# A change to a kernel

A Trainium2 kernel in raw Bass. Each change is traced through the code before it is run; then its result is given, and at the end why.

## The inputs

From the reference program:

~~~python
D_MODEL = 1024
BATCH = 1
SEQ = 256
DEPTH = 1
CHUNK = 64
MEM_LEN = 256
CONV_DIM = D_MODEL
CONV_WIDTH = 3
SB_HEADS = 16
SB_HEAD_DIM = 64
SB_DIM = SB_HEADS * SB_HEAD_DIM
SB_BLOCK = 128
X_HEADS = 4
X_HEAD_DIM = 256
X_DIM = X_HEADS * X_HEAD_DIM
N_BRANCH = 3
D_FF = 4 * D_MODEL
EPS = 1e-6
IN_SPLITS = [CONV_DIM, CONV_DIM, CONV_DIM, SB_DIM, SB_DIM, SB_DIM, X_DIM, N_BRANCH * D_MODEL]
IN_COLS = int(sum(IN_SPLITS))
DEPTH_2 = 2
FOX_HEADS = 8
FOX_HEAD_DIM = 64
FOX_WIDTH = FOX_HEADS * FOX_HEAD_DIM
RET_HEADS = 4
RET_HEAD_DIM = 128
RET_WIDTH = RET_HEADS * RET_HEAD_DIM
MIX_WIDTH = FOX_WIDTH + RET_WIDTH
IN_COLS_2 = 3 * FOX_WIDTH + FOX_HEADS + 4 * RET_WIDTH
D_FF_2 = 4 * D_MODEL
Q_BLOCK = 128
RET_CHUNK = 128
ROPE_BASE = 10000.0
LN_EPS = 1e-5
GN_EPS = 1e-5
DEEPNORM_ALPHA = (2 * DEPTH_2) ** 0.25
DEEPNORM_BETA = (8 * DEPTH_2) ** -0.25
_drawn_inputs = setup_inputs
def setup_inputs(seed=0):
    out = dict(first_inputs(seed))
    for name, value in second_inputs(seed + 1).items():
        if name != "x":
            out[name + "_2"] = value
    return out
def setup_inputs(seed=0):
    import zlib
    import numpy as np
    out = dict(_drawn_inputs(seed))
    spreads = {}
    factors = {'g_mix': 2.689,
     'g_mem': 8.0,
     'q_norm_g': 8.0,
     'k_norm_g': 8.0,
     'g_mlp': 3.034,
     'ret_gn_g_2': 8.0}
    for name, (base, spread) in spreads.items():
        noise = np.random.default_rng([zlib.crc32(name.encode()), seed]).standard_normal(out[name].shape)
        drawn = base * np.exp(spread * noise) if base else spread * noise
        out[name] = __import__('jax').numpy.asarray(drawn.astype(out[name].dtype))
    for name, factor in factors.items():
        out[name] = (out[name] * factor).astype(out[name].dtype)
    return out
~~~

## The kernel

This version passes the check below. Parts that the changes do not touch are left out, as marked.

~~~python
import numpy as np
import concourse.bass as bass
from concourse import mybir
from contextlib import ExitStack
F32 = mybir.dt.float32
F32R = mybir.dt.float32r
ALU = mybir.AluOpType
ACT = mybir.ActivationFunctionType
AX = mybir.AxisListType
P = 128
D = 1024
T = 256
KT = D // P
FF = 4 * D
HALF = KT * 256
LAYERS = 2
EPS_RMS, EPS_LN, EPS_GN = 1e-6, 1e-5, 1e-5
ALPHA = (2 * LAYERS) ** 0.25
SV, SQK, CC, CH, CB, MK, MV, XQ = 0, 4, 12, 16, 20, 24, 28, 32
GATED = {"sb": 36, "x": 44, "conv": 52}
# ... lines 21 to 27 stand in the diff
HALVES2 = 50
EVACS1, EVACS2 = 60, 12
FOX_HEADS, RET_HEADS = 8, 4
SB_PAIRS, X_HEADS = 8, 4
G_MIX, G_MEM, G_Q, G_K, CONVW = 0, 8, 16, 18, 20
PARAMS1 = 44
B_F, W_F, PARAMS2 = 0, 1, 65
N_MLP, N_END, N_LN = 0, 1, 2
# ... lines 36 to 45 left out
def build(nc, mem_t, x_t, x, w1, w2, rows1, rows2, rows3, par1, par2, con1, con2, turns, out):
    with ExitStack() as ctx:
        def sb(name, shape, dt=F32):
            return ctx.enter_context(nc.sbuf_tensor(name, shape, dt))
        def sem(name):
            return ctx.enter_context(nc.semaphore(name))
# ... lines 52 to 54 left out
        H_hi, H_lo = sb("H_hi", [P, KT, T], F32R), sb("H_lo", [P, KT, T], F32R)
        R_hi, R_lo = sb("R_hi", [P, KT, T], F32R), sb("R_lo", [P, KT, T], F32R)
        Q_hi, Q_lo = sb("Q_hi", [P, KT, T], F32R), sb("Q_lo", [P, KT, T], F32R)
        B1, B2, B3 = (sb(f"B{i}", [P, KT, T]) for i in (1, 2, 3))
        B4 = sb("B4", [P, KT, T + 2])
        B5, B6, B7 = (sb(f"B{i}", [P, KT, T]) for i in (5, 6, 7))
# ... lines 61 to 63 left out
        sqh = sb("sqh", [P, 2, 512])
        rs = sb("rs", [P, 3, T])
        cst = sb("cst", [P, CONSTS1])
        par = sb("par", [P, PARAMS1])
        lpar = sb("lpar", [P, PARAMS2])
        wf_hi, wf_lo = sb("wf_hi", [P, PARAMS2 - W_F], F32R), sb("wf_lo", [P, PARAMS2 - W_F], F32R)
        small = sb("small", [P, 4, 16])
        ident, gt = cst[:, C_ID:C_ID + P], cst[:, C_GT:C_GT + P]
        le_one = cst[:, C_LE:C_LE + 2 * P]
        le, ones = cst[:, C_LE:C_LE + P], cst[:, C_ONE:C_ONE + P]
# ... lines 74 to 78 left out
        kx, qx = B6, B7
# ... lines 80 to 84 left out
        X = B2[:, :, :].rearrange("p a t -> p (a t)").rearrange("p (m n) -> p m n", m=2)
# ... lines 86 to 118 left out
        gps = ctx.enter_context(nc.psum_tensor("gps", [P, 4, 512], F32))
        aps = ctx.enter_context(nc.psum_tensor("aps", [P, 4, 512], F32))
        raw_loaded = [sem("raw_loaded0"), sem("raw_loaded1")]
        x_piece = [sem(f"x_piece{i}") for i in range(4)]
        w_piece = [sem(f"w_piece{i}") for i in range(8)]
        names = """qk_scaled front_g front_hi front_lo vs_var vs_log vs_scale mem_loaded x_loaded par_loaded cst_loaded con_loaded lpar_loaded out_stored
            hi_ready lo_ready gemm_done evac act_step dve_step pads
            nsq nsum nvar nlog nrow nt nhi nlo resid acc_ready sqsum rows_loaded gn_row_loaded
            t_sq t_var t_log t_z t_tr
# ... lines 128 to 134 stand in the diff
            f_sp f_decay f_out f_in0 f_in1 fx_s fx_l fx_max fx_e fx_p fx_t fx_pt fx_o fx_ohi fx_oe
# ... lines 136 to 141 stand in the diff
            return gps[:, ((1, 2), (3, 0))[m][cp], :]
        def chunk(buf, m, j):
            return buf[:, m, 512 * j:512 * (j + 1)]
        def turned(m, j):
            return aps[:, 2 * m + j, :]
# ... lines 147 to 150 left out
        def up_bank(par_, a):
            return gps[:, (2 * par_ + a + 1) % 4, :]
# ... lines 153 to 171 left out
        def _(sp):
# ... lines 173 to 176 left out
            sp.dma_start(par[:, :], par1).then_inc(s["par_loaded"], 16)
# ... lines 178 to 188 left out
            sp.dma_start(B7[:, :, :], mem_t.rearrange("(k p) t -> p k t", p=P)).then_inc(s["mem_loaded"], 16)
# ... lines 190 to 194 left out
            sp.wait_ge(s["sb_z"], SB_PAIRS)
# ... lines 196 to 202 left out
            sp.wait_ge(s["cx_s"], X_HEADS)
            sp.dma_start(g_mlp, rows1[0:1, :].to_broadcast([P, D])).then_inc(s["rows_loaded"], 16)
# ... lines 205 to 247 left out
        def _(act):
# ... lines 249 to 258 left out
            def bank(l, ringsize=3):
                return gps[:, l % ringsize, :]
            def two(ap):
                return ap.rearrange("p (a t) -> p a t", a=2)
            def evac(dst, src, done, scale=1.0):
                act.wait_ge(s["gemm_done"], done)
                act.activation(dst, src, ACT.Copy, scale=scale).then_inc(s["evac"], 1)
            def rsqrt_start(v, tmp, r0, done):
                st.mark(act.activation(tmp, v, ACT.Ln))
                st.settle()
                act.activation(r0, tmp, ACT.Exp, scale=-0.5).then_inc(done, 1)
            def squares(src, sq, q0, q1, done):
                act.activation(sq[:, 2 * q0:2 * q1, 0:T], src[:, 2 * q0:2 * q1, :], ACT.Square)\
                   .then_inc(done, 1)
# ... lines 273 to 275 left out
            def rms_hi(i, q, nbuf, hi):
                act.wait_ge(s["nt"], i * 4 + (q + 1))
                act.activation(hi[:, 2 * q:2 * q + 2, :], nbuf[:, 2 * q:2 * q + 2, 0:T], ACT.Copy)\
                   .then_inc(s["nhi"], 1)
            def turn_hi(n, i, hi):
                m, j = i // 2, i % 2
                act.wait_ge(s["t_tr"], 4 * n + i + 1)
                act.activation(operand(hi, m, j), four(turned(m, j)), ACT.Copy)\
                   .then_inc(s["nhi"], 1)
# ... lines 285 to 290 left out
            def mlp_norm():
                def squared(m, j):
                    act.wait_ge(s["resid"], 2 * m + j + 1)
                    act.activation(dump[:, j, :], chunk(X, m, j), ACT.Square, scale=1.0 / 32,
                                   accum_out=stats[:, m, 20 + j:21 + j]).then_inc(s["t_sq"], 1)
# ... lines 296 to 361 left out
            def sb_out(i):
                act.wait_ge(s["sb_o"], i + 1)
                act.activation(Q_hi[:, i, :], gps[:, 3, 0:T], ACT.Copy).then_inc(s["sb_ohi"], 1)
            def sb_softplus(i):
# ... lines 366 to 369 left out
                st.mark(act.activation(b, aps[:, 0:2, 0:384], ACT.Abs))
                st.settle()
                st.mark(act.activation(b, b, ACT.Exp, scale=-1.0))
                st.settle()
                act.activation(b, b, ACT.Ln, bias=one_col).then_inc(s["sb_sp"], 1)
            def sb_exp(i):
                act.wait_ge(s["sb_arg"], i + 1)
# ... lines 377 to 391 stand in the diff
                   .then_inc(s["cx_oe"], 1)
            def cx_copy(h):
                act.wait_ge(s["cx_t"], h + 1)
                if h >= 1:
                    act.wait_ge(s["cx_o"], h)
                act.activation(xpt, aps[:, 3, :], ACT.Copy).then_inc(s["cx_pt"], 1)
            def cx_exp(h):
# ... lines 399 to 401 left out
                for t in range(2):
                    act.activation(xp[:, t, :], aps[:, h % 2, t * T:(t + 1) * T], ACT.Exp,
                                   bias=small[:, 1, 2 * h + t:2 * h + t + 1], scale=1.0 / 16,
                                   accum_out=small[:, 2, 2 * h + t:2 * h + t + 1]).then_inc(s["cx_exp"], 1)
# ... lines 406 to 415 left out
            def values_out(j):
                for m in range(2):
                    act.wait_ge(s["gemm_done"], 2 * j + 2)
                    act.activation(chunk(vs, m, j), bank(2 * j + m), ACT.Identity,
                                   scale=small[:, 3, 2 + m:3 + m]).then_inc(s["evac"], 1)
# ... lines 421 to 442 left out
            for h in range(SQK, FFN1):
                ps = bank(h)
                if h < SQK + 2:
                    act.wait_ge(s["qk_scaled"], h - SQK + 1)
                    act.sem_inc(s["evac"], 1)
                elif h < CC:
                    i = (h - SQK) // 2
                    if h % 2 == 0:
                        evac(qs[:, 2 * i:2 * i + 2, :], two(ps), h + 1, scale=0.125)
                    else:
                        evac(ks[:, 2 * i:2 * i + 2, :], two(ps), h + 1)
                elif h < CH:
                    i = h - CC
                    evac(u[:, 2 * i:2 * i + 2, 2:T + 2], two(ps), h + 1)
                elif h < MK:
                    if staged_n >= 2:
                        act.wait_ge(s["staged_free"], staged_n - 1)
# ... lines 460 to 467 stand in the diff
                            evac(chunk(vx, m, (h - MV) // 2), bank(h - 1 + m), h + 1)
                elif h < WO1:
                    if (h - 36) % 4 == 1:
                        for m in range(2):
                            act.wait_ge(s["gemm_done"], h + 1)
                            act.wait_ge(s["staged_free"], staged_n + m - 1)
                            act.activation(gate[:, m, :], bank(h - 1 + m), ACT.Sigmoid).then_inc(s["evac"], 1)
                    elif (h - 36) % 4 == 3:
                        for m in range(2):
                            act.wait_ge(s["staged_free"], staged_n - 1)
                            evac(staged[:, m, :], bank(h - 1 + m), h + 1)
# ... lines 479 to 487 left out
                if h == MEM0:
                    act.wait_ge(s["mem_loaded"], 16)
                    for a in range(2):
                        squares(B7, B5, 2 * a, 2 * a + 2, s["nsq"])
                if h == MEM0 + 2:
                    rms_start(1)
                if SB0 <= h <= SB0 + 18 and h % 2 == 0:
# ... lines 495 to 497 left out
                    if t < SB_PAIRS:
                        sb_softplus(t)
                    if 1 <= t <= SB_PAIRS:
                        sb_exp(t - 1)
                if h + 4 < FFN1 + 2:
# ... lines 503 to 521 stand in the diff
                    cx_copy(h - x0 - 1)
                if x0 <= h < x0 + X_HEADS:
# ... lines 524 to 529 stand in the diff
            mlp_norm()
            act.wait_ge(s["staged_free"], staged_n)
            ffn(0, FFN1, 0)
            for i in range(4):
                turn_hi(N_END, i, H_hi)
            for a in range(2):
                split(HALVES1, LFQ + a)
            for ly in range(LAYERS):
# ... lines 538 to 547 left out
                def fox_out(c):
                    act.wait_ge(s["fx_o"], ly * 4 + c + 1)
                    act.activation(Q_hi[:, c, :], gps[:, 3, 0:T], ACT.Copy).then_inc(s["fx_ohi"], 1)
                def fox_copy(c):
                    act.wait_ge(s["fx_t"], ly * 4 + c + 1)
                    act.activation(fpt, aps[:, 2:4, 0:384], ACT.Copy).then_inc(s["fx_pt"], 1)
# ... lines 554 to 566 left out
                for l in range(LWO):
                    ps = bank(l + 2)
                    done = h0 + (l + 1)
# ... lines 570 to 578 left out
                    elif l == LRG + 1:
                        for m in range(2):
                            act.wait_ge(s["gemm_done"], done)
                            act.activation(rsig[:, m, :], bank(LRG + 2 + m), ACT.Sigmoid).then_inc(s["rg_sig"], 1)
# ... lines 583 to 605 left out
                for m in range(2):
# ... lines 607 to 610 left out
                    act.activation(gs[:, 36:40], gs[:, 52:56], ACT.Exp, scale=-0.5).then_inc(s["gn_log"], 1)
                for m in range(2):
                    gs = gn_stats[:, m, :]
                    act.wait_ge(s["gn_r"], ly * 2 + m + 1)
                    for h in range(RET_HEADS):
                        c = slice(h * P, (h + 1) * P)
                        ins = act.activation(ro[:, m, c], retention_out(m)[:, c], ACT.Identity,
                                             scale=gs[:, 44 + h:45 + h], bias=gs[:, 48 + h:49 + h])
# ... lines 619 to 633 left out
        def _(dve):
# ... lines 635 to 638 left out
                                  w_hi[:, ring(l), :].bitcast(F32), ALU.subtract)\
                   .then_inc(s["lo_ready"], 1)
            def split_gates(n):
                dve.wait_ge(s["wf_hi_ready"], n + 1)
                dve.tensor_tensor(wf_lo[:, :], lpar[:, W_F:PARAMS2], wf_hi[:, :].bitcast(F32), ALU.subtract)\
# ... lines 644 to 656 stand in the diff
                st.mark(dve.tensor_tensor(a, a, r0, ALU.mult))
                st.settle()
                ins = dve.scalar_tensor_tensor(r, a, 1.5, r0, ALU.add, ALU.mult)
                if done is None:
                    st.mark(ins)
                    st.settle()
                else:
                    ins.then_inc(done, 1)
            def square_sums(squared):
                dve.wait_ge(s["nsq"], squared)
                st.mark(dve.tensor_tensor(B5[:, 0:4, :], B5[:, 0:4, :], B5[:, 4:8, :], ALU.add))
# ... lines 668 to 684 left out
            def rms_lo(i, q, nbuf, hi, lo):
                dve.wait_ge(s["nhi"], i * 4 + (q + 1))
                dve.tensor_tensor(lo[:, 2 * q:2 * q + 2, :], nbuf[:, 2 * q:2 * q + 2, 0:T],
                                  hi[:, 2 * q:2 * q + 2, :].bitcast(F32), ALU.subtract)\
                   .then_inc(s["nlo"], 1)
            def rows(r, n):
                return rs[:, r, :].unsqueeze(1).to_broadcast([P, n, T])
            def root(i, m):
                v, r0, a, r = (stats[:, m, c:c + 1] for c in (14, 15, 16, 17))
                dve.wait_ge(s["t_log"], 2 * i + m + 1)
                newton(v, r0, a, r, None)
            def turn_lo(n, i, hi, lo):
                m, j = i // 2, i % 2
                dve.wait_ge(s["nhi"], 4 * (n + 2) + i + 1)
                dve.tensor_tensor(operand(lo, m, j), four(turned(m, j)),
                                  operand(hi, m, j).bitcast(F32), ALU.subtract)\
                   .then_inc(s["nlo"], 1)
# ... lines 702 to 713 left out
            def mlp_norm(last):
# ... lines 715 to 717 left out
                def rooted(m):
                    dve.wait_ge(s["t_sq"], 2 * m + 2)
                    st.settle()
                    dve.tensor_scalar(stats[:, m, 14:15], stats[:, m, 20:21], stats[:, m, 21:22],
                                      EPS_RMS, ALU.add, ALU.add).then_inc(s["t_var"], 1)
# ... lines 723 to 740 left out
            def layer_norm(n, out, hi, lo, last, amid=None):
# ... lines 742 to 753 left out
                def finished(m, j):
                    t = chunk(X, m, j)
                    dve.scalar_tensor_tensor(t, t, stats[:, m, 17:18], b_row[:, 512 * j:512 * (j + 1)],
                                             ALU.mult, ALU.add).then_inc(s["t_z"], 1)
# ... lines 758 to 834 left out
            def mask_diagonals(b, done):
# ... lines 836 to 838 left out
                ins.then_inc(done, 1)
            def sb_out(i):
                dve.wait_ge(s["sb_ohi"], i + 1)
                dve.tensor_tensor(Q_lo[:, i, :], gps[:, 3, 0:T], Q_hi[:, i, :].bitcast(F32),
                                  ALU.subtract).then_inc(s["sb_olo"], 1)
            def sb_parts(i):
# ... lines 845 to 848 left out
                st.mark(dve.scalar_tensor_tensor(soft[:, :, :], z, 0.0, b, ALU.max, ALU.add))
                st.settle()
                mask_diagonals(soft, s["sb_soft"])
                dve.scalar_tensor_tensor(b, z, 0.0, b, ALU.min, ALU.subtract).then_inc(s["sb_lb"], 1)
            def sb_arg(i):
                b = spb[:, i % 2, :, :]
                dve.wait_ge(s["sb_t"], i + 1)
                dve.wait_ge(s["sb_lb"], i + 1)
                dve.tensor_tensor(b, b, aps[:, 2:4, 0:384], ALU.subtract).then_inc(s["sb_arg"], 1)
# ... lines 858 to 878 stand in the diff
                                          AX.X, ALU.max))
                st.settle()
                dve.tensor_scalar(small[:, 1, 2 * h:2 * h + 2], small[:, 0, 2 * h:2 * h + 2],
                                  -1.0 / 16, None, ALU.mult).then_inc(s["cx_max"], 1)
            def cx_scale(h):
                dve.wait_ge(s["cx_exp"], 2 * h + 2)
                st.mark(dve.reciprocal(small[:, 3, 2 * h:2 * h + 2], small[:, 2, 2 * h:2 * h + 2]))
                st.settle()
                for t in range(2):
                    ins = dve.tensor_scalar(xp[:, t, :], xp[:, t, :],
                                            small[:, 3, 2 * h + t:2 * h + t + 1], None, ALU.mult)
# ... lines 890 to 915 left out
            def scaled_half(i):
                dst, factor = ((qs, 0.125), (ks, 1.0))[i]
                h = SQK + i
                dve.wait_ge(s["gemm_done"], h + 1)
                dve.scalar_tensor_tensor(dst[:, 0:2, :], two(gps[:, h % 3, :]), factor, rows(2, 2),
                                         ALU.mult, ALU.mult).then_inc(s["qk_scaled"], 1)
# ... lines 922 to 937 left out
            dve.wait_ge(s["nlo"], 4)
            dve.memset(u[:, :, 0:2], 0.0).then_inc(s["pads"], 1)
            staged_n = 0
            for h in range(SQK, FFN1):
# ... lines 942 to 951 left out
                if CH <= h < MK:
                    dve.wait_ge(s["evac"], h + 1)
# ... lines 954 to 956 left out
                    if h < CB:
                        t = u[:, 2 * i:2 * i + 2, 2:T + 2]
                        dve.wait_ge(s["pads"], 1)
                        dve.tensor_tensor(t, t, sg, ALU.mult).then_inc(s["staged_free"], 1)
# ... lines 961 to 971 left out
                    else:
                        t = y[:, 2 * i:2 * i + 2, :]
                        dve.tensor_tensor(t, t, sg, ALU.mult).then_inc(s["staged_free"], 1)
                elif 36 <= h < WO1 and (h - 36) % 4 == 3:
                    for m in range(2):
                        dve.wait_ge(s["evac"], h + m)
# ... lines 978 to 980 left out
                        if h < GATED["x"]:
                            dve.tensor_tensor(t, sg, gg, ALU.mult).then_inc(s["staged_free"], 1)
                        else:
                            st.mark(dve.tensor_tensor(sg, sg, gg, ALU.mult))
                            st.settle()
                            dve.tensor_tensor(t, t, sg, ALU.add).then_inc(s["staged_free"], 1)
# ... lines 987 to 1001 left out
                if MEM0 + 2 <= h < MEM0 + 6:
                    q = h - MEM0 - 2
                    rms_tile(q, B7, B5, g_mem)
                    if q:
# ... lines 1006 to 1015 stand in the diff
                    dve.wait_ge(s["cv_hi"], i + 1)
# ... lines 1017 to 1023 stand in the diff
                if h == GATED["x"] - 1:
                    for i in range(4):
                        dve.wait_ge(s["ox_hi"], i + 1)
                        dve.tensor_tensor(Q_lo[:, 2 * i:2 * i + 2, :], ox[:, 2 * i:2 * i + 2, :],
                                          Q_hi[:, 2 * i:2 * i + 2, :].bitcast(F32), ALU.subtract)\
# ... lines 1029 to 1034 stand in the diff
            def ended(m, j):
                sum_done(N_END, m, j, HALVES1)
                residual(m, j, acc(m, j), None)
            ended(0, 0)
            ended(0, 1)
            ended(1, 0)
            turn_lo(N_END, 0, H_hi, H_lo)
            ended(1, 1)
            for i in range(1, 4):
                turn_lo(N_END, i, H_hi, H_lo)
# ... lines 1045 to 1047 left out
            for ly in range(LAYERS):
# ... lines 1049 to 1052 left out
                def fox_decays():
# ... lines 1054 to 1056 left out
                    dve.tensor_tensor_scan(decays, one_col[0:FOX_HEADS, :].to_broadcast([FOX_HEADS, T]),
                                           gate_tmp, 0.0, ALU.mult, ALU.subtract).then_inc(s["f_decay"], 1)
                def fox_max(c):
# ... lines 1060 to 1064 left out
                    heads = slice(2 * c, 2 * c + 2)
# ... lines 1066 to 1073 left out
                    dve.tensor_tensor(diagonal, diagonal, block_mask, ALU.add).then_inc(s["fx_l"], 1)
# ... lines 1075 to 1081 left out
                def fox_scale(c):
# ... lines 1083 to 1088 left out
                    dve.tensor_tensor(fl[:, :, 128:384], fl[:, :, 128:384], second.to_broadcast([P, 2, T]),
                                      ALU.mult).then_inc(s["fx_p"], 1)
# ... lines 1091 to 1094 left out
                def rotate(u):
                    x = turning[:, u, :].rearrange("p (h d j) -> p h d j", h=4, d=2)
                    dve.wait_ge(s["evac"], e0 + evac_count((LRQ if u < 2 else LRK) + u % 2))
# ... lines 1098 to 1106 left out
                    dve.tensor_tensor(x, x, rott, ALU.add).then_inc(s["rt_x"], 1)
# ... lines 1108 to 1146 left out
                def gn_moments(m):
# ... lines 1148 to 1157 left out
                    dve.tensor_scalar(gs[:, 32:36], gs[:, 25:32:2], EPS_GN, None, ALU.add).then_inc(s["gn_v"], 1)
# ... lines 1159 to 1165 left out
                def gn_gated(m):
                    dve.wait_ge(s["gn_n"], ly * 2 + m + 1)
                    dve.tensor_tensor(ro[:, m, :], ro[:, m, :], rg[:, m, :], ALU.mult).then_inc(s["gn_y"], 1)
# ... lines 1169 to 1199 left out
        def _(pe):
# ... lines 1201 to 1220 left out
            def rows_first(h0, l, bank_, op_hi, op_lo, split_count=None):
                pe.wait_ge(s["lo_ready"], h0 + (l + 1))
                if split_count is not None:
                    ins = rows_part(l, bank_, op_hi, op_lo, range(2), range(KT), split_count)
                else:
                    for nt in range(2):
                        ins = rows_part(l, bank_, op_hi, op_lo, (nt,), range(KT))
                ins.then_inc(s["gemm_done"], 1)
# ... lines 1229 to 1248 left out
            def tokens_half(h0, l, g, banks, op_hi, op_lo, second_free=None, freed="evac"):
                pe.wait_ge(s["lo_ready"], h0 + (l + 1))
                tokens_part(l, gps[:, banks[0], :], 0, g, op_hi, op_lo, start=(g == 0), stop=(g == 1))
                if second_free is not None:
                    pe.wait_ge(s[freed], second_free)
                tokens_part(l, gps[:, banks[1], :], 1, g, op_hi, op_lo, start=(g == 0), stop=(g == 1))\
                    .then_inc(s["gemm_done"], 1)
            def turn(n, i, src, ready, count):
                pe.wait_ge(ready, count + i + 1)
# ... lines 1258 to 1268 left out
            def tokens_after_norm(h0, l, n, banks, op_hi, op_lo, src, ready, count):
                for m in range(2):
                    for g in range(2):
# ... lines 1272 to 1274 left out
                        ins = tokens_part(l + g, banks[m], m, g, op_hi, op_lo, start=(g == 0),
                                          stop=(g == 1), hi_ready=(s["nhi"], c), lo_ready=(s["nlo"], c),
                                          between=(n, i + 1, src, ready, count) if i < 3 else None)
# ... lines 1278 to 1284 left out
            def ffn(h0, l0, n, src, ready, count, after):
# ... lines 1286 to 1297 left out
                def last_down(l, par_, uu):
                    pe.wait_ge(s["hidden"], uu)
                    for m in range(2):
                        for a in range(2):
                            pe.wait_ge(s["lo_ready"], h0 + (l + a + 1))
                            ins = tokens_part(l + a, acc(m, a), m, par_, Q_hi, Q_lo, stop=True,
                                              between=after if m and a else None)
# ... lines 1305 to 1323 left out
            def sb_scores(i):
                if i >= 1:
                    pe.wait_ge(s["sb_lb"], i)
# ... lines 1327 to 1332 left out
            def sb_between(i):
# ... lines 1334 to 1336 left out
                for hh in range(2):
                    pe.matmul(aps[:, 2 + hh, 0:384], gt, soft[:, hh, :], start=True, stop=False)
                    ins = pe.matmul(aps[:, 2 + hh, 128:256], ones, soft[:, hh, 256:384],
                                    start=False, stop=True)
                ins.then_inc(s["sb_t"], 1)
            def sb_values(i):
                pe.wait_ge(s["sb_a"], i + 1)
                if i >= 1:
                    pe.wait_ge(s["sb_olo"], i)
                for hh in range(2):
                    c = (2 * i + hh) * 64
                    a = spb[:, i % 2, hh, :]
                    out = gps[64 * hh:64 * hh + 64, 3, :]
                    pe.matmul(out[:, 0:256], vs[:, 0, c:c + 64], a[:, 0:256], start=True, stop=False)
# ... lines 1351 to 1368 stand in the diff
                    for j in range(2):
                        ins = pe.matmul(aps[:, h % 2, t * T:(t + 1) * T],
                                        qx[:, 2 * h + j, t * P:(t + 1) * P], kx[:, 2 * h + j, :],
                                        start=(j == 0), stop=(j == 1))
# ... lines 1373 to 1378 stand in the diff
                    for t in range(2):
                        ins = pe.transpose(aps[:, 3, m * T + t * P:m * T + (t + 1) * P],
                                           xp[:, t, m * P:(m + 1) * P], ident)
                ins.then_inc(s["cx_t"], 1)
            def cx_values(h):
                pe.wait_ge(s["cx_pt"], h + 1)
                if h >= 1:
                    pe.wait_ge(s["cx_oe"], h)
# ... lines 1387 to 1409 left out
            for m in range(2):
                for j in range(2):
                    pe.matmul(aps[:, 2, m:m + 1], B5[:, j, m * P:(m + 1) * P], one_col,
                              start=(m == 0 and j == 0), stop=(j == 1), skip_group_check=True)
            sum_tiles(B5, (0, 1), aps[:, 3, 0:T], True, True).then_inc(s["nsum"], 1)
            for h in range(2, FFN1):
                if 3 <= h < WO1:
                    pe.wait_ge(s["evac"], h - 2)
                if h < SQK:
                    tokens_half(0, h, h % 2, (2, 0), Q_hi, Q_lo, 1 if h == 2 else None)
                elif h < SQK + 2:
# ... lines 1421 to 1433 stand in the diff
                    second_free = h - 1 if g == 0 else None
                    if (h - 36) % 4 < 2:
                        tokens_half(0, h, g, banks, H_hi, H_lo, second_free)
                    elif h < GATED["conv"]:
                        if h == GATED["sb"] + 2:
                            pe.wait_ge(s["sb_olo"], SB_PAIRS)
# ... lines 1440 to 1443 left out
                        tokens_half(0, h, g, banks, Q_hi, Q_lo, second_free)
# ... lines 1445 to 1461 left out
                elif h == WO1 + 2:
                    for m in range(2):
                        for a in range(2):
                            pe.wait_ge(s["lo_ready"], h + a + 1)
                            ins = tokens_part(h + a, acc(m, a), m, 1, Q_hi, Q_lo, stop=True,
                                              hi_ready=(s["mg_hi"], m + 3), lo_ready=(s["mg_lo"], m + 3),
                                              between=(N_MLP, 0, scaled, s["t_z"], 0) if m and a else None)
                            ins.then_inc(s["acc_ready" if m == 0 else "gemm_done"], 1)
                if h == MEM0 + 2:
                    pe.wait_ge(s["nrow"], 1)
                    pe.wait_ge(s["sqsum"], 2)
                    sum_tiles(B5, (0, 1), aps[:, 3, 0:T], True, True).then_inc(s["nsum"], 1)
                if SB0 <= h <= SB0 + 18 and h % 2 == 0:
# ... lines 1475 to 1477 left out
                    if t < SB_PAIRS:
                        if t % 2 == 0:
                            pe.wait_ge(s["evac"], SQK + t + 2)
                        if t == 0:
                            pe.wait_ge(s["nrow"], 2)
# ... lines 1483 to 1491 stand in the diff
                    cx_transpose(h - x0 - 1)
                if x0 <= h < x0 + X_HEADS:
                    cx_scores(h - x0)
            pe.wait_ge(s["evac"], EVACS1)
            ffn(0, FFN1, 0, scaled, s["t_z"], 0, (N_END, 0, X, s["resid"], 4))
            pe.wait_ge(s["con_loaded"], 16)
            for ly in range(LAYERS):
# ... lines 1499 to 1556 left out
                def w_out():
                    def half_ready(l):
                        pe.wait_ge(s["lo_ready"], h0 + (l + 1))
                    def free(l):
                        pe.wait_ge(s["evac"], e0 + evac_count(l))
# ... lines 1562 to 1579 left out
                    for m in range(2):
                        for a in range(2):
                            half_ready(LWO + 2 + a)
                            ins = tokens_part(p + LWO + 2 + a, wo_acc(m, a), m, 1, Q_hi, Q_lo, stop=True,
                                              hi_ready=(s["gn_hi"], ly * 2 + m + 1),
                                              lo_ready=(s["gn_lo"], ly * 2 + m + 1),
                                              between=(N_LN + 2 * ly, 0, X, s["t_z"], 4 * (1 + 2 * ly))
# ... lines 1587 to 1589 left out
                for l in range(LWO):
                    if l > LFQ and (l in (LFK, LFQ2, LFK2) or l % 2 == 0):
                        pe.wait_ge(s["evac"], e0 + evac_count(l - 3))
# ... lines 1593 to 1624 left out
                    if 4 <= l <= 10 and l % 2 == 0:
                        if l in (4, 8):
                            pe.wait_ge(s["evac"], e0 + evac_count(l - 1))
# ... lines 1628 to 1671 left out
def kernel(**inputs):
# ... lines 1673 to 1675 left out
    def halves(w):
        j = w.shape[1] // 256
        return w.reshape(KT, P, j, 256).transpose(2, 1, 0, 3).reshape(j, P, HALF)
    def deep_halves(w):
        j = w.shape[0] // 512
        return w.reshape(j, 4, P, w.shape[1] // 512, 512).transpose(0, 3, 2, 1, 4).reshape(-1, P, HALF)
    def value_halves(w):
        return np.concatenate([deep_halves(w[:, c:c + 512]) for c in range(0, w.shape[1], 512)])
    def mlp_order(up, down):
        u, d = halves(up), deep_halves(down)
        parts = [value_halves(up[:, 0:512]), u[2:4], d[0:2]]
        for j in range(2, 8):
            parts += [u[2 * j:2 * j + 2], d[2 * j - 2:2 * j]]
        return parts + [d[14:16]]
# ... lines 1690 to 1701 stand in the diff
    w2 = []
    for ly in range(LAYERS):
        w = a["w_in_2"][ly]
        fq, fk = halves(w[:, 0:512]), halves(w[:, 512:1024])
        w2.append(np.concatenate(
            [value_halves(w[:, 1024:1536]), fq[0:1], fk[0:1], value_halves(w[:, 1544:2056]), fq[1:2], fk[1:2],
             value_halves(w[:, 2056:2568]), value_halves(w[:, 3080:3592]), value_halves(w[:, 2568:3080]),
             deep_halves(a["w_out_2"][ly])]
            + mlp_order(a["w_ff1_2"][ly], a["w_ff2_2"][ly])))
    w2 = np.concatenate(w2)
# ... lines 1712 to 1733 left out
~~~

## The check

Each version is built for the chip and then run in the instruction-level simulator with its race detector on. The run must end, and the outputs must be finite and agree with the reference within bounds. A version can fail by a data race, a semaphore race, a deadlock, NaN or inf, wrong values, a read of memory that it has not written, or a refusal by the build. The simulator fills memory that was never written with NaN and refuses most reads of bytes that still belong to an earlier tile.

## Change 1, to the kernel above

~~~diff
--- before.py
+++ after.py
@@ -21,7 +21,7 @@
 WO1 = 60
 MEM0 = 6
 SB0 = 10
-HN0 = 29
+CV0, X0 = 32, 37
 FFN1 = 64
 HALVES1 = 96
 LFV, LFQ, LFK, LRQ, LFQ2, LFK2, LRK, LRG, LRV, LWO, LFFN = 0, 2, 3, 4, 6, 7, 8, 10, 12, 14, 18
@@ -128,7 +128,7 @@
             up_tr
             staged_free conv_y cv_hi cv_lo
             sb_z sb_sp sb_soft sb_lb sb_t sb_arg sb_e sb_a sb_o sb_ohi sb_olo
-            hsq hn_sum hn_var hn_log hn_row hn_norm
+            hd_sq hd_var hd_log hd_r hd_z hd_tr hd_out
             cx_s cx_max cx_exp cx_p cx_t cx_pt cx_o cx_oe ox_hi ox_lo
             mg mg_tr mg_hi mg_lo ffn_relu ffn_sq ffn_hi hidden
             wf_hi_ready wf_lo_ready f_mm f_gate
@@ -136,6 +136,12 @@
             rt_x rt_tr rt_c rg_sig rg_t rn_s rn_m rn_o gn_v gn_log gn_r gn_n gn_y gn_tr gn_hi gn_lo""".split()
         s = {n: sem(n) for n in names}
         block = ctx.enter_context(nc.Block())
+        heads_ends = (MK + 1, MK + 3, XQ + 1, XQ + 3)
+        heads = sqh
+        hd_sum, hd_v, hd_tmp, hd_r0 = (small[:, i, 8:12] for i in range(4))
+        hd_a, hd_r = small[:, 2, 12:16], small[:, 3, 12:16]
+        def heads_bank(n, j):
+            return aps[:, j if n < 3 else 2 + j, :]
         def acc(m, cp):
             return aps[:, 2 * m + cp, :]
         def wo_acc(m, cp):
@@ -377,15 +383,16 @@
                 b = spb[:, i % 2, :, :]
                 act.activation(b, b, ACT.Exp).then_inc(s["sb_e"], 1)
             def head_squares(n):
-                i = n % 4
-                act.wait_ge(s["evac"], (MK + n if n < 4 else XQ + n - 4) + 1)
-                if n >= 2:
-                    act.wait_ge(s["hn_sum"], n - 1)
-                act.activation(two(sqh[:, n % 2, :]), (kx if n < 4 else qx)[:, 2 * i:2 * i + 2, :],
-                               ACT.Square).then_inc(s["hsq"], 1)
-            def head_rsqrt(n):
-                act.wait_ge(s["hn_var"], n + 1)
-                rsqrt_start(rs[:, 2, :], rs[:, 0, :], rs[:, 1, :], s["hn_log"])
+                act.wait_ge(s["evac"], heads_ends[n] + 1)
+                for m in range(2):
+                    for a in range(2):
+                        c = 2 * m + a
+                        ins = act.activation(B7[:, 4 + c, :], heads[:, m, a * T:(a + 1) * T], ACT.Square,
+                                             accum_out=hd_sum[:, c:c + 1])
+                ins.then_inc(s["hd_sq"], 1)
+            def head_log(n):
+                act.wait_ge(s["hd_var"], n + 1)
+                rsqrt_start(hd_v, hd_tmp, hd_r0, s["hd_log"])
             def cx_out(h):
                 act.wait_ge(s["cx_o"], h + 1)
                 act.activation(ox[:, 2 * h:2 * h + 2, :], two(aps[:, 2, :]), ACT.Copy)\
@@ -460,8 +467,12 @@
                     evac(staged[:, staged_n % 2, :], ps, h + 1)
                     staged_n += 1
                 elif h < MV or XQ <= h < XQ + 4:
-                    i = h - (MK if h < MV else XQ)
-                    evac((kx if h < MV else qx)[:, 2 * i:2 * i + 2, :], two(ps), h + 1)
+                    if h in heads_ends:
+                        n = heads_ends.index(h)
+                        act.wait_ge(s["hd_tr"], n)
+                        for m in range(2):
+                            evac(heads[:, m, :], bank(h - 1 + m), h + 1)
+                        head_squares(n)
                 elif h < XQ:
                     if (h - MV) % 2:
                         for m in range(2):
@@ -503,19 +514,17 @@
                     split(0, h + 4)
                 if MEM0 + 2 <= h < MEM0 + 6:
                     rms_hi(1, h - MEM0 - 2, B5, R_hi)
-                if HN0 - 1 <= h < HN0 + 7:
-                    head_squares(h - HN0 + 1)
-                if HN0 <= h < HN0 + 8:
-                    head_rsqrt(h - HN0)
-                if XQ <= h < XQ + 4:
-                    i = h - XQ
+                if h in heads_ends:
+                    head_log(heads_ends.index(h))
+                if CV0 <= h < CV0 + 4:
+                    i = h - CV0
                     act.wait_ge(s["gemm_done"], XQ)
                     act.wait_ge(s["conv_y"], i + 1)
                     act.activation(R_hi[:, 2 * i:2 * i + 2, :], y[:, 2 * i:2 * i + 2, :], ACT.Copy)\
                        .then_inc(s["cv_hi"], 1)
-                if h == XQ + 3:
+                if h == CV0 + 3:
                     act.wait_ge(s["cv_lo"], 4)
-                x0 = XQ + 3
+                x0 = X0
                 if x0 + 2 <= h < x0 + 2 + X_HEADS:
                     cx_out(h - x0 - 2)
                 if x0 + 1 <= h < x0 + 1 + X_HEADS:
@@ -524,6 +533,7 @@
                     cx_exp(h - x0)
                 if h == GATED["x"] - 1:
                     act.wait_ge(s["gemm_done"], h + 1)
+                    act.wait_ge(s["cx_oe"], X_HEADS)
                     for i in range(4):
                         act.activation(Q_hi[:, 2 * i:2 * i + 2, :], ox[:, 2 * i:2 * i + 2, :], ACT.Copy)\
                            .then_inc(s["ox_hi"], 1)
@@ -644,13 +654,6 @@
                    .then_inc(s["wf_lo_ready"], 1)
             def two(ap):
                 return ap.rearrange("p (a t) -> p a t", a=2)
-            def rsqrt(ps, scale, eps, v, r0, a, r, ready, log, count, done, between=None):
-                dve.tensor_scalar(v, ps, scale, eps, ALU.mult, ALU.add).then_inc(ready, 1)
-                if between is not None:
-                    between()
-                dve.wait_ge(ready, count)
-                dve.wait_ge(log, count)
-                newton(v, r0, a, r, done)
             def newton(v, r0, a, r, done):
                 st.mark(dve.scalar_tensor_tensor(a, v, -0.5, r0, ALU.mult, ALU.mult))
                 st.settle()
@@ -858,21 +861,28 @@
             def sb_mask(i):
                 dve.wait_ge(s["sb_e"], i + 1)
                 mask_diagonals(spb[:, i % 2, :, :], s["sb_a"])
-            def head_norm(n):
-                i = n % 4
-                dst = kx if n < 4 else qx
-                g = G_K if n < 4 else G_Q
-                dve.wait_ge(s["hn_sum"], n + 1)
-                if n >= 1:
-                    dve.wait_ge(s["hn_norm"], n)
-                rsqrt(gps[:, 3, 0:T], 1.0 / 256, EPS_RMS, rs[:, 2, :], rs[:, 1, :], rs[:, 0, :],
-                      rs[:, 2, :], s["hn_var"], s["hn_log"], n + 1, s["hn_row"])
-                dve.wait_ge(s["hn_row"], n + 1)
+            def head_var(n):
+                dve.wait_ge(s["hd_sq"], n + 1)
+                dve.tensor_scalar(hd_v, hd_sum, 1.0 / 256, EPS_RMS, ALU.mult, ALU.add).then_inc(s["hd_var"], 1)
+            def head_scale(n):
+                dve.wait_ge(s["hd_var"], n + 1)
+                dve.wait_ge(s["hd_log"], n + 1)
+                newton(hd_v, hd_r0, hd_a, hd_r, s["hd_r"])
+                dve.wait_ge(s["hd_r"], n + 1)
+                for m in range(2):
+                    for a in range(2):
+                        c = 2 * m + a
+                        t = heads[:, m, a * T:(a + 1) * T]
+                        ins = dve.tensor_scalar(t, t, hd_r[:, c:c + 1], None, ALU.mult)
+                ins.then_inc(s["hd_z"], 1)
+            def head_gain(n):
+                p = n % 2
+                dst, g = (kx, G_K) if n < 2 else (qx, G_Q)
+                dst = dst[:, :, :].rearrange("p (h j) t -> p h j t", j=2)
+                dve.wait_ge(s["hd_tr"], n + 1)
                 for j in range(2):
-                    t = dst[:, 2 * i + j, :]
-                    ins = dve.scalar_tensor_tensor(t, t, par[:, g + j:g + j + 1], rs[:, 2, :],
-                                                   ALU.mult, ALU.mult)
-                ins.then_inc(s["hn_norm"], 1)
+                    dve.tensor_scalar(dst[:, 2 * p:2 * p + 2, j, :], two(heads_bank(n, j)),
+                                      par[:, g + j:g + j + 1], None, ALU.mult).then_inc(s["hd_out"], 1)
             def cx_max(h):
                 dve.wait_ge(s["cx_s"], h + 1)
                 st.mark(dve.tensor_reduce(small[:, 0, 2 * h:2 * h + 2], two(aps[:, h % 2, :]),
@@ -1006,10 +1016,12 @@
                         rms_lo(1, q - 1, B5, R_hi, R_lo)
                 if h == MEM0 + 6:
                     rms_lo(1, 3, B5, R_hi, R_lo)
-                if HN0 <= h < HN0 + 8:
-                    head_norm(h - HN0)
-                if XQ <= h < XQ + 4:
-                    i = h - XQ
+                if h - 2 in heads_ends:
+                    head_gain(heads_ends.index(h - 2))
+                if h in heads_ends:
+                    head_var(heads_ends.index(h))
+                if CV0 <= h < CV0 + 4:
+                    i = h - CV0
                     if i == 0:
                         dve.wait_ge(s["staged_free"], 8)
                         dve.sem_inc(s["conv_y"], 4)
@@ -1017,7 +1029,7 @@
                     dve.tensor_tensor(R_lo[:, 2 * i:2 * i + 2, :], y[:, 2 * i:2 * i + 2, :],
                                       R_hi[:, 2 * i:2 * i + 2, :].bitcast(F32), ALU.subtract)\
                        .then_inc(s["cv_lo"], 1)
-                x0 = XQ + 3
+                x0 = X0
                 if x0 <= h < x0 + X_HEADS:
                     cx_max(h - x0)
                     cx_scale(h - x0)
@@ -1029,6 +1041,8 @@
                            .then_inc(s["ox_lo"], 1)
                 if h + 4 < FFN1 + 2:
                     split(0, h + 4)
+                if h in heads_ends:
+                    head_scale(heads_ends.index(h))
             dve.wait_ge(s["x_loaded"], 16)
             mlp_norm(FFN1)
             ffn(0, FFN1, 0)
@@ -1351,18 +1365,21 @@
                     ins = pe.matmul(out[:, 128:256], vs[:, 1, c:c + 64], a[:, 256:384],
                                     start=False, stop=True)
                 ins.then_inc(s["sb_o"], 1)
-            def head_sum(n):
-                pe.wait_ge(s["hsq"], n + 1)
+            def turn_heads(n):
+                pe.wait_ge(s["hd_z"], n + 1)
                 if n == 0:
-                    pe.wait_ge(s["sb_olo"], SB_PAIRS)
+                    pe.wait_ge(s["sb_lb"], SB_PAIRS)
                 else:
-                    pe.wait_ge(s["hn_row"], n)
+                    pe.wait_ge(s["hd_out"], 2 * n)
                 for j in range(2):
-                    ins = pe.matmul(gps[:, 3, 0:T], ones, sqh[:, n % 2, j * T:(j + 1) * T],
-                                    start=(j == 0), stop=(j == 1))
-                ins.then_inc(s["hn_sum"], 1)
+                    for a in range(2):
+                        for m in range(2):
+                            c = a * T + m * P
+                            ins = pe.transpose(heads_bank(n, j)[:, c:c + P],
+                                               heads[:, m, a * T + j * P:a * T + (j + 1) * P], ident)
+                ins.then_inc(s["hd_tr"], 1)
             def cx_scores(h):
-                pe.wait_ge(s["hn_norm"], 4 + h + 1)
+                pe.wait_ge(s["hd_out"], 2 * (3 + h // 2))
                 if h >= 2:
                     pe.wait_ge(s["cx_exp"], 2 * (h - 1))
                 for t in range(2):
@@ -1373,6 +1390,8 @@
                 ins.then_inc(s["cx_s"], 1)
             def cx_transpose(h):
                 pe.wait_ge(s["cx_p"], h + 1)
+                if h == 0:
+                    pe.wait_ge(s["hd_out"], 8)
                 if h >= 1:
                     pe.wait_ge(s["cx_pt"], h)
                 for m in range(2):
@@ -1421,13 +1440,16 @@
                     rows_first(0, h, h % 3, Q_hi, Q_lo)
                 elif h < CC:
                     rows_first(0, h, h % 3, H_hi, H_lo, (s["nhi"], s["nlo"], 0, (1, 2, 3, 4)) if h == SQK + 2 else None)
-                elif h < MK or XQ <= h < XQ + 4:
+                elif h < MK:
                     rows_first(0, h, h % 3, H_hi, H_lo)
-                elif h < MV:
-                    rows_first(0, h, h % 3, R_hi, R_lo, (s["nhi"], s["nlo"], 4, (1, 2, 3, 4)) if h == MK else None)
                 elif h < XQ:
-                    g = (h - MV) % 2
+                    g = (h - MK) % 2
+                    if h == MK:
+                        pe.wait_ge(s["nlo"], 8)
                     tokens_half(0, h, g, ((h - g) % 3, (h - g + 1) % 3), R_hi, R_lo, h - 1 if g == 0 else None)
+                elif h < XQ + 4:
+                    g = (h - XQ) % 2
+                    tokens_half(0, h, g, ((h - g) % 3, (h - g + 1) % 3), H_hi, H_lo, h - 1 if g == 0 else None)
                 elif h < WO1:
                     g, first = (h - 36) % 2, GATED["conv"] + 2
                     banks = ((h - g) % 3, (h - g + 1) % 3)
@@ -1483,9 +1505,9 @@
                         sb_scores(t)
                     if 1 <= t <= SB_PAIRS:
                         sb_between(t - 1)
-                if HN0 <= h < HN0 + 8:
-                    head_sum(h - HN0)
-                x0 = XQ + 3
+                if h - 2 in heads_ends:
+                    turn_heads(heads_ends.index(h - 2))
+                x0 = X0
                 if x0 + 2 <= h < x0 + 2 + X_HEADS:
                     cx_values(h - x0 - 2)
                 if x0 + 1 <= h < x0 + 1 + X_HEADS:
@@ -1690,12 +1712,11 @@
     def pairs(g, w):
         return [value_halves(x[:, c:c + 512]) for c in (0, 512) for x in (g, w)]
     win, kv = a["w_in"][0], a["w_mem_kv"][0]
-    col = [halves(win[:, i * D:(i + 1) * D]) for i in range(7)]
-    c_h, c_b, c_c, sq, sk, sv, xq = col
+    c_h, c_b, c_c, sq, sk = (halves(win[:, i * D:(i + 1) * D]) for i in range(5))
     g0, g1, g2 = (win[:, i * D:(i + 1) * D] for i in (7, 8, 9))
     w1 = np.concatenate(
-        [value_halves(win[:, 5 * D:6 * D]), np.stack([sq, sk], axis=1).reshape(-1, P, HALF), c_c, c_h, c_b, halves(kv[:, :D]),
-         value_halves(kv[:, D:]), xq]
+        [value_halves(win[:, 5 * D:6 * D]), np.stack([sq, sk], axis=1).reshape(-1, P, HALF), c_c, c_h, c_b, value_halves(kv[:, :D]),
+         value_halves(kv[:, D:]), value_halves(win[:, 6 * D:7 * D])]
         + pairs(g1, a["w_sb_out"][0]) + pairs(g2, a["w_x_out"][0])
         + pairs(g0, a["w_conv_out"][0]) + [deep_halves(a["w_out"][0])]
         + mlp_order(a["w_up"][0], a["w_down"][0]))
~~~

### Trace

1. Hunks in order.
   - Constants: HN0 goes; CV0=32 and X0=37 come.
   - Semaphores: hn_* become hd_*.
   - Names: `heads_ends`=(25,27,33,35), `heads`=sqh, statistics in `small[:, i, 8:16]`, `heads_bank` in aps.
   - ACT: `head_squares`, `head_log`, evacuation into `heads`; conv at CV0; x0=37; a cx_oe wait.
   - DVE: `rsqrt` and `head_norm` go; `head_var`, `head_scale`, `head_gain` come.
   - PE: `turn_heads` replaces `head_sum`; cx waits change; h=24..27 and 32..35 become `tokens_half`.
   - Host: K and xq weights become `value_halves`.

2. Weights and layout. `value_halves(kv[:, :D])` gives columns 0:512 as two K-groups (h=24,25), then 512:1024 (26,27). Pair 24/25 therefore yields tokens on partitions and heads 0,1 in 512 columns. `win[:, 6*D:7*D]` is the old `col[6]`, xq. Each list still supplies 8 halves with V, so later positions stay. H and R are the same normalised operands as before.

3. gps ring. Does each token pair find free banks?
   - h=24: banks (0,1). evac>=22 frees bank 0 (held h=21); second_free=23 frees bank 1 (h=22).
   - h=26: banks (2,0). evac>=24 frees h=23's bank 2; 25 frees the first result of pair 24.
   - h=28: banks (1,2), with evac 26 and 27.
   - h=32: banks (2,0). Pair 28 used (1,2) and pair 30 used (0,1); evac>=30 frees bank 2 and 31 frees bank 0.
   - h=36: banks (0,1), with 34 and 35.
   - ACT drains `bank(h - 1 + m)` at odd h, the same banks. Two increments per pair keep the total at 60=EVACS1.

4. The old rows path took the memory operand with split waits up to nlo 8. Now `pe.wait_ge(s["nlo"], 8)` at MK covers all four quarters. DVE gives the last at h=12, so it is reachable.

5. Transpose arithmetic. Source `heads[:, m, a*T+j*P : ...]` is token block m, head a, dimension half j. It lands in bank j at a*T+m*P. `two(...)` gives [P, a, t], written to `dst[:, 2*p:2*p+2, j, :]`, tiles 2*(2p+a)+j. Scores read `2 * h + j`. The gain `par[:, g + j]` is now per partition, correctly per dimension. The square sum covers 256 columns, scaled 1/256. Each bank holds exactly 512 fp32. The transposes are 4-byte, with `ident`, as in `cx_transpose`. GpSimd is not involved.

6. aps at h=27. Banks 0,1 held the sb scores. Could pair 7 still be read? `sb_lb`>=8 follows DVE's read of z, and that sits behind ACT's softplus. The remaining `sb_arg(7)` reads banks 2,3, not 0,1. The removed `sb_olo` wait guarded gps bank 3, which the new code does not write; the Q operand still has its own wait at h=38.
   - n=1 (h=29) waits hd_out>=2; n=2 (h=35) waits 4.
   - n=3 (h=37) uses banks 2,3. PE has passed sb_values(7), whose sb_a>=8 follows sb_e and so sb_arg's reads.

7. cx start. At h=37 `cx_scores(0)` waits hd_out>=6: kx complete, q heads 0,1 complete, banks 0,1 read. `cx_scores(1)` waits the same. `cx_scores(2)` waits 8, when `head_gain(3)` has written tiles 4..7. Does bank 3 get overwritten by `cx_transpose(0)` while gain(3) reads it? The added `hd_out` 8 wait closes that, and bank 2 in `cx_values(0)` follows through cx_t and cx_pt.

8. The heads buffer. ACT rewrites it at n only after `hd_tr`>=n, so PE's reads, and behind them DVE's in-place scaling (`hd_z`), are over. DVE's scaling follows hd_log, hence hd_sq on the last square; ScalarE is strict FIFO. The squares wait on `evac` up to their own pair's count. After the sb phase no printed line uses sqh until later phases.

9. The dump B7[:, 4:8, :]. B7 held the memory input. Its last DVE read is `rms_tile(3)` at h=11, and ACT waited on nt for that in `rms_hi`, so h=25 is ordered after it. Successive squares are separated by `head_log`, which waits hd_var behind hd_sq. `head_gain(2)` writes tiles 0..3 while squares(3) may write 4..7: disjoint. `head_gain(3)` follows hd_tr 4, after the squares. Does another buffer live in B7 from h=12 to 32? The alias lines are left out. B7 holds memory through h=11, while q, k and sb work have already begun, and qx occupied B7 from 32 while y and vx were live; a conflict is not visible.

10. Statistics. Columns 8:16 of `small` miss the cx columns 0:8 and the value scale at 2:4. hd_sum is rewritten only after ACT has waited hd_var. hd_r0 for n+1 follows hd_var n+2, issued after DVE's own wait on `hd_r` n+1. hd_r is rewritten after `head_gain` of the previous n, which waited hd_tr behind hd_z: gain(0) precedes scale(1) at h=27, gain(2) precedes scale(3) at h=35. Same-engine read-after-write is guarded: `hd_r` is waited before use and `hd_var` before newton. This matters because the Trainium skill's VectorE page says DRAIN does not make that safe.

11. Deadlock trips.
    - h=25: ACT evacuates after gemm_done 26, squares; DVE var; ACT log; DVE scale. Weight halves for h=26..28 were split in earlier trips.
    - h=27: ACT waits hd_tr 1. PE does h=27 needing only evac>=25, then turns group 0, with hd_z 1 from DVE h=25. DVE gain(0) then var(1), satisfied by ACT after hd_tr 1.
    - h=29: PE needs hd_z 2 and hd_out 2, both from DVE h=27.
    - h=35: PE needs evac>=33, has 34; turns group 2; ACT then evacuates group 3; DVE gain(2), var(3).
    - h=37: PE needs evac>=35, has 36; turns group 3. No cycle.

12. Tail. CV0 equals the old XQ. cx_out now runs h=39..42, before the conversion at 43, and ACT waits cx_oe 4 itself. DVE waits ox_hi. The g_mlp DMA still waits cx_s 4, after all q/k use.

13. Removed `rsqrt`: does anyone else call it? Printed callers are only `head_norm`; `root` and the new code call `newton`. Lines 668-684 are left out, and its unused-looking `between` argument leaves some doubt. The `heads = slice(...)` in `fox_max` is local to that function.

14. No fault follows from the printed lines. The riskiest access is PE's write of aps banks 2,3 and their reuse at h=37..39, closed by `pe.wait_ge(s["hd_out"], 8)`. Residual doubt is in the unseen callers of `rsqrt` and aliases of B7 and sqh. The forecast is that the version will pass.

Verdict before the run: it passes the check (chance of passing: 85 in 100).

### Result

The version passed the check. It also gave the right result on a Trainium2 chip.

## Why change 1 passed

A near version failed with a data race:

~~~text
RaceCondition: Single-core race (core 0)
READ(B3) without proper synchronization with prior op WRITE(B3) which is Activation instruction #203, but this READ is only synchronized with Activation instructions through #201.
Prior Instruction I-803 : ACT Activation wait:S[cx_o]>=4 out=[dt.float32@B3_set+1536:[[2048, 128], [1, 512]]] in=[dt.float32@aps_set+1024:[[2048, 128], [1, 512]], 0, 1, 0] func=ActivationFunctionType.Copy  update:S[cx_oe]++1
Current Instruction I-817 : ACT Activation out=[dt.float32r@Q_hi_set+1536:[[2048, 128], [1, 512]]] in=[dt.float32@B3_set+1536:[[2048, 128], [1, 512]], 0, 1, 0] func=ActivationFunctionType.Copy  update:S[ox_hi]++1
~~~

From that version to this one:

~~~diff
--- before.py
+++ after.py
@@ -534,4 +534,5 @@
                 if h == GATED["x"] - 1:
                     act.wait_ge(s["gemm_done"], h + 1)
+                    act.wait_ge(s["cx_oe"], X_HEADS)
                     for i in range(4):
                         act.activation(Q_hi[:, 2 * i:2 * i + 2, :], ox[:, 2 * i:2 * i + 2, :], ACT.Copy)\
~~~

The version could most easily have broken at ACT's last read of `ox`. `X0` is 37, so `cx_out(3)`, which writes the last part of `ox` (B3), is issued in trip 42. The copies from `ox` into `Q_hi` come in trip 43. `act.wait_ge(s["cx_oe"], X_HEADS)` makes them wait until all four `cx_out` copies have completed.

The near version lacks only that line. The message names the pair: I-803 (after `cx_o`>=4, writes B3_set+1536, increments `cx_oe`) and I-817, which reads the same bytes. I-817 was synchronized only through Activation #201, and the write is #203. The rule is the message's: one engine's queue order does not order a read after a write.

`gemm_done`>=44 does not help. Before that matmul PE waits `evac`>=41, which ACT raises in trip 41, ahead of `cx_out(3)`.

In the kernel before the change `x0 = XQ + 3` is 35, so `cx_out(3)` was in trip 40. The same `evac`>=41 came from the first sigmoid of trip 41, after it, so `gemm_done` carried the order. Moving `x0` by two trips lost this, and the added wait restores it. Its increments come from ACT's earlier trips 39 to 42, so it cannot block. The near version on a chip: not run.

The trace in hindsight. Step 12 decided the case. It puts `cx_out` at "h=39..42", before the conversion at 43, and notes that "ACT waits cx_oe 4 itself". It does not say why `gemm_done` alone fails or that the order came through `evac` before, and step 14 ranks `hd_out` 8 as the riskiest access instead.

Steps 8 and 9 rest on left-out aliases of sqh and B7. Step 6 rests on left-out call sites of `sb_values`, and step 13 on left-out callers of `rsqrt`. The pass settles those four doubts for the simulator: no missing name, no conflict found. The chip run gave the right result.

To carry over. When a change moves a producer to a later trip on its engine, recount which semaphore value the same engine's reader relied on and whether that value is still raised after the producer. If not, a wait that covers the producer, such as a direct wait on its semaphore, or an explicit drain is needed, even within one engine.
